# A change to a kernel

A Trainium2 kernel in raw Bass for eight cores. Each change is traced through the code before it is run; then its result is given, and at the end why.

## The inputs

From the reference program:

~~~python
D_MODEL = 1024
BATCH = 8
SEQ = 4096
DEPTH = 1
D_MIX = D_MODEL
D_CONV = D_MIX // 2
D_RNN = D_MIX - D_CONV
N_RNN_HEADS = 8
RNN_HEAD_DIM = D_RNN // N_RNN_HEADS
CONV_WIDTH = 31
RNN_CONV_WIDTH = 4
RG_C = 8.0
D_FF = ((8 * D_MODEL // 3 + 127) // 128) * 128
N_SUBLAYERS = 3
MACARON_W = 0.5
EPS = 1e-6
kernel_name = "hymba_style_conformer_rglru_macaron_adaln_block"
def setup_inputs(seed: int = 0) -> dict:
    key = jax.random.key(seed)
    ks = jax.random.split(key, 32)
    f32 = jnp.float32
    L = DEPTH
    nrm = lambda k, shape, s: jax.random.normal(k, shape, f32) * s
    gain = lambda k, shape: 1.0 + 0.05 * jax.random.normal(k, shape, f32)
    a0 = jax.random.uniform(ks[20], (L, D_RNN), f32, 0.9, 0.999)
    s = a0 ** (1.0 / RG_C)
    lru_lambda = jnp.log(s) - jnp.log1p(-s)
    return {
        "x": jax.random.normal(ks[0], (BATCH, SEQ, D_MODEL), f32),
        "c": jax.random.normal(ks[1], (BATCH, D_MODEL), f32),
        "w_mod": nrm(ks[2], (L, D_MODEL, 3 * N_SUBLAYERS * D_MODEL), 0.5 * D_MODEL ** -0.5),
        "b_mod": nrm(ks[3], (L, 3 * N_SUBLAYERS * D_MODEL), 0.02),
        "g_ffn1": gain(ks[4], (L, D_MODEL)),
        "w_ffn1_in": nrm(ks[5], (L, D_MODEL, 2 * D_FF), D_MODEL ** -0.5),
        "w_ffn1_out": nrm(ks[6], (L, D_FF, D_MODEL), D_FF ** -0.5),
        "g_mix": gain(ks[7], (L, D_MODEL)),
        "w_in": nrm(ks[8], (L, D_MODEL, 2 * D_CONV + 2 * D_RNN), D_MODEL ** -0.5),
        "conv_w": nrm(ks[9], (L, CONV_WIDTH, D_CONV), CONV_WIDTH ** -0.5),
        "conv_b": nrm(ks[10], (L, D_CONV), 0.02),
        "ln_g": gain(ks[11], (L, D_CONV)),
        "ln_b": nrm(ks[12], (L, D_CONV), 0.02),
        "rnn_conv_w": nrm(ks[13], (L, RNN_CONV_WIDTH, D_RNN), RNN_CONV_WIDTH ** -0.5),
        "rnn_conv_b": nrm(ks[14], (L, D_RNN), 0.02),
        "w_a": nrm(ks[15], (L, N_RNN_HEADS, RNN_HEAD_DIM, RNN_HEAD_DIM), RNN_HEAD_DIM ** -0.5),
        "b_a": nrm(ks[16], (L, D_RNN), 0.02),
        "w_i": nrm(ks[17], (L, N_RNN_HEADS, RNN_HEAD_DIM, RNN_HEAD_DIM), RNN_HEAD_DIM ** -0.5),
        "b_i": nrm(ks[18], (L, D_RNN), 0.02),
        "lru_lambda": lru_lambda,
        "w_out": nrm(ks[19], (L, D_MIX, D_MODEL), D_MIX ** -0.5),
        "g_ffn2": gain(ks[21], (L, D_MODEL)),
        "w_ffn2_in": nrm(ks[22], (L, D_MODEL, 2 * D_FF), D_MODEL ** -0.5),
        "w_ffn2_out": nrm(ks[23], (L, D_FF, D_MODEL), D_FF ** -0.5),
        "w_fmod": nrm(ks[24], (D_MODEL, 2 * D_MODEL), 0.5 * D_MODEL ** -0.5),
        "b_fmod": nrm(ks[25], (2 * D_MODEL,), 0.02),
        "g_final": gain(ks[26], (D_MODEL,)),
    }
~~~

## The kernel

This version passes the check below. Parts that the changes do not touch are left out, as marked.

~~~python
import numpy as np
import concourse.bass as bass
import concourse.mybir as mybir
from contextlib import ExitStack
from concourse.bass_utils import run_bass_kernel_spmd
F32 = mybir.dt.float32
BF16 = mybir.dt.bfloat16
AF = mybir.ActivationFunctionType
ALU = mybir.AluOpType
D = 1024
DFF = 2816
SEQ = 4096
T = 512
# ... lines 14 to 16 left out
FC = 22
HK = 11
# ... lines 19 to 32 left out
M_SH1, M_SC1, M_GT1, M_SH2, M_SC2, M_GT2, M_SH3, M_SC3, M_GT3, M_SHF, M_SCF = range(0, 88, 8)
B11, B21, B22, T1, T2, T3, T4 = range(7)
NS = 8
US, OS = 66, 32
NB = 4
WSLOTS = 8
# ... lines 39 to 53 left out
ROWS = {0: [M_GT1], 1: [M_SC2, M_SH2, M_GT2], 2: [M_SC3], 3: [M_SH3], 4: [M_GT3], 5: [M_SCF], 6: [M_SHF]}
# ... lines 55 to 59 left out
        self.at = {}
# ... lines 61 to 63 left out
    def then_inc(self, sig, key, by=1):
        if self.ins is None:
            sig.n += by
            sig.at[key] = sig.n
        else:
            self.ins.then_inc(sig.sem, by)
        return self
# ... lines 71 to 74 left out
    def wait_ge(self, sig, key):
        if self.h is None:
            return
        v = sig.at[key]
        if self.met.get(sig, 0) < v:
            self.met[sig] = v
            self.h.wait_ge(sig.sem, v)
    def matmul(self, out, lhsT, rhs, start, stop, more=False):
        return Made(self.h and self.h.matmul(out, lhsT=lhsT, rhs=rhs, start=start, stop=stop, skip_group_check=more))
    def activation(self, out, in_, func, bias=0.0, scale=1.0):
        return Made(self.h and self.h.activation(out=out, in_=in_, func=func, bias=bias, scale=scale))
    def tensor_tensor(self, out, in0, in1, op):
        return Made(self.h and self.h.tensor_tensor(out=out, in0=in0, in1=in1, op=op))
    def stt(self, out, in0, scalar, in1, op0, op1, accum_out=None):
        if accum_out is None:
            return Made(self.h and self.h.scalar_tensor_tensor(out=out, in0=in0, scalar=scalar, in1=in1, op0=op0, op1=op1))
        return Made(self.h and self.h.scalar_tensor_tensor(out=out, in0=in0, scalar=scalar, in1=in1, op0=op0, op1=op1, accum_out=accum_out))
# ... lines 92 to 95 left out
    def tensor_copy(self, out, in_):
        return Made(self.h and self.h.tensor_copy(out=out, in_=in_))
# ... lines 98 to 101 left out
    def dma(self, out, in_):
        return Made(self.h and self.h.dma_start(out=out, in_=in_))
class Ring:
    def __init__(self):
        self.order, self.place, self.over = [], {}, {}
    def take(self, key):
        if key not in self.place:
# ... lines 109 to 111 left out
    def done(self, key, sig, event, slot):
        self.over[key] = (sig, event, slot)
class Norm:
    def __init__(self, key, tile, x, landed, out, scale, shift, before):
        self.key, self.tile, self.x, self.landed, self.out = key, tile, x, landed, out
        self.scale, self.shift, self.before = scale, shift, before
def build_program(n_tiles=SEQ // T):
    nc = bass.Bass("TRN2", target_bir_lowering=False)
    dt_in = lambda name, shape: nc.dram_tensor(name, shape, F32, kind="ExternalInput").ap()
    x_d = dt_in("x", [n_tiles * 512, 2 * T])
# ... lines 122 to 124 left out
    wmod_d = dt_in("wmod", [88 * 128, 1024])
# ... lines 126 to 134 left out
    row = lambda d, n: d[n * 128:(n + 1) * 128, :]
    with ExitStack() as es:
        sb = lambda name, shape, dt=F32: es.enter_context(nc.sbuf_tensor("sb_" + name, shape, dt))
        signal = lambda name: Signal(es.enter_context(nc.semaphore(name)))
        hid_t = sb("hid", [128, 44 * 512], BF16)
        half_t = sb("half", [128, 7 * 2048], BF16)
        slab_t = [sb(f"slab{i}", [128, 2048], BF16)[:] for i in range(WSLOTS)]
# ... lines 142 to 147 left out
        vecs = sb("vecs", [128, NV])[:]
        gates = sb("gates", [128, 8, 128], BF16)[:]
        modr = sb("modr", [128, 88])[:]
        modv = sb("modv", [128, 88])[:]
        gs_t = sb("gs", [128, 32])[:]
        gth_t = sb("gth", [128, 16])[:]
        lam4, lam8 = sb("lam4", [128, 4])[:], sb("lam8", [128, 4])[:]
        bah = sb("bah", [128, 8])[:]
        hst = sb("hst", [128, 4])[:]
        uh = sb("uh", [128, 12])[:]
# ... lines 158 to 164 stand in the diff
        OUTB = (1, 2, 3, 0)
        K = lambda i, n=1: ar_t[:, 1024 * i:1024 * (i + n)]
        h2 = lambda i, e: ar_t[:, 512 * (2 * i + e):512 * (2 * i + e) + 512]
        b1 = lambda i, q: ar_t[:, 256 * (4 * i + q):256 * (4 * i + q) + 256].bitcast(BF16)
        hid = lambda hf, t2, k: hid_t[:, 512 * ((2 * hf + t2) * HK + k):][:, 0:512]
        half = lambda m, k: half_t[:, 2048 * m + 512 * k:][:, 0:512]
        half_row = lambda m: half_t[:, 2048 * m:2048 * m + 2048]
        ga = lambda j: gate_t[:, 512 * (j % 2):][:, 0:512]
        gb = lambda j: gate_t[:, 1024 + 512 * (j % 2):][:, 0:512]
        gc = lambda j: gate_t[:, 2048 + 512 * (j % 2):][:, 0:512]
        ux = lambda n: ux_t[:, (T + 3) * n:(T + 3) * n + T + 3]
        XN2 = [gate_t[:, 0:1024], gate_t[:, 1024:2048], gate_t[:, 2048:3072], ux_t[:, 0:1024]]
        XN = [K(i) for i in range(4)]
# ... lines 178 to 181 left out
        col = lambda t, n: t[:, n:n + 1]
        gs = {M_SC1: gs_t[:, 0:8], M_SC2: gs_t[:, 8:16], M_SC3: gs_t[:, 16:24], M_SCF: gs_t[:, 24:32]}
        gth = {M_GT1: gth_t[:, 0:8], M_GT3: gth_t[:, 8:16]}
        eps_ap, lnh_ap = cst[:, 0:1], cst[:, 1:2]
        s_prod = signal("s_prod")
# ... lines 187 to 189 left out
        s_evict = signal("s_evict")
        s_nact = signal("s_nact")
        s_mact = signal("s_mact")
        s_gate = signal("s_gate")
        s_sums = signal("s_sums")
        s_res = signal("s_res")
        s_ndve = signal("s_ndve")
        s_mdve = signal("s_mdve")
        s_rows = signal("s_rows")
        s_first = signal("s_first")
        s_firsta = signal("s_firsta")
        s_const = signal("s_const")
        slab_in = {q: [signal(f"s_slab{q}{i}") for i in range(WSLOTS)] for q in ("sp", "pl")}
        slab_kept = [signal(f"s_kept{i}") for i in range(WSLOTS)]
        k_in = [signal(f"s_kin{i}") for i in range(18)]
        k_out = [signal(f"s_kout{i}") for i in range(18)]
        x2_in = [signal(f"s_x2in{i}") for i in range(4)]
        x2_out = [signal(f"s_x2out{i}") for i in range(4)]
        cx_in = [signal(f"s_cxin{i}") for i in range(5)]
# ... lines 209 to 214 left out
        ring = Ring()
# ... lines 216 to 218 left out
        summing = lambda s: s in (0, 1, 4)
        by_dve = summing
        up_w = lambda s: "w1i" if s < 4 else "w2i"
# ... lines 222 to 227 stand in the diff
            return Norm((s, "e%d" % p, i), 2 * p + i, xs, x2_in if i else k_in[0:4],
                        [xs[f // 2][:, 512 * (f % 2):512 * (f % 2) + 512] for f in range(8)], M_SCF, M_SHF, None)
        def norms(s):
            out = []
            if s < NS - 1:
                nxt, pr = s + 1, (s + 1) % 4
                msc, msh = (M_SC1, M_SH1) if nxt < 4 else (M_SC3, M_SH3)
                for t2 in range(2):
                    rows_ = ((B11, B21), (T1, B22))[t2]
                    out.append(Norm((s, "f", t2), 2 * pr + t2, XN2 if t2 else XN, x2_in if t2 else k_in[0:4],
# ... lines 238 to 260 left out
        S, DD = [K(12), K(14)], K(16)[:, 0:512].bitcast(BF16)
# ... lines 262 to 324 left out
        def slab_source(key):
# ... lines 326 to 341 left out
            return "pl" if s == 0 else "sp", row((w_src if s == 0 else w_scr)[nm], r + key[2]), 2048
        def kept_place(key):
            kind, s = key[0], key[1]
            if kind == "i":
                return row(w_scr[up_w(s)], key[2])[:, 0:2048]
            if kind == "o":
                w = 512 * (KG[key[3]][1] - KG[key[3]][0])
                return row(w_scr[dn_w(s)], 3 * key[2] + key[3])[:, 0:w]
            nm, r = {"glu": ("win", 4), "ux": ("win", 0), "uy": ("win", 2), "dcw": ("dcw", 0), "wout": ("wout", 0)}[kind]
# ... lines 351 to 358 stand in the diff
            q.wait_ge(sig, event)
            if ("k", old) in kept_at:
                q.wait_ge(slab_kept[n % WSLOTS], old)
        def kept_before(key):
            kind, s = key[0], key[1]
            if kind == "i":
# ... lines 365 to 367 left out
                raw, sums = ("i", base, key[2], 0), ("i", 4 if base else 1, key[2], 1)
# ... lines 369 to 383 left out
        def weight_sums(q, s, j):
            key, src = ("i", s, j, 1), ("i", s, j, 0)
            i, made = ring.place[src] % WSLOTS, slab_t[ring.place[key] % WSLOTS]
            slab_free(q, ring.place[key])
            q.wait_ge(slab_in["pl" if casting(s) else "sp"][i], src)
            blk = lambda n: slab_t[i][:, 512 * n:512 * n + 512]
            out = lambda n: made[:, 512 * n:512 * n + 512]
            a21, a11, a12, a22 = (blk(n) for n in range(4))
            q.tensor_tensor(out(0), a21, a22, ALU.add).then_inc(s_sums, ("s1",) + key)
            q.tensor_tensor(out(2), a11, a21, ALU.subtract)
            q.wait_ge(s_sums, ("s1",) + key)
            q.tensor_tensor(out(1), out(0), a11, ALU.subtract).then_inc(s_sums, ("s2",) + key)
            q.wait_ge(s_sums, ("s2",) + key)
            q.tensor_tensor(out(3), a12, out(1), ALU.subtract).then_inc(s_sums, key)
        def tensor_program(pe):
# ... lines 399 to 401 left out
            def side(name, sig, event):
                b = SIDE[turn[0] % 3]
                turn[0] += 1
                if b in over:
                    pe.wait_ge(*over[b])
                over[b] = (sig, event)
                side_bank[name] = b
                return b
            def slab(key):
                i = ring.take(key)
                who = slab_source(key)[0]
                if who == "dve":
                    pe.wait_ge(s_sums, key)
                else:
                    pe.wait_ge(slab_in[who][i], key)
                return slab_t[i]
            def product(s, j, name, b, m, first):
# ... lines 419 to 422 left out
                w = slab(("i", s, j, part))
                for k in range(4):
                    got = pe.matmul(bank(b), w[:, 128 * (c + k):128 * (c + k) + 128], half(m, k), first and k == 0, k == 3, not first)
                return got
            def p_a(s, j):
                b = XB[j % 3]
                if b in over:
# ... lines 430 to 466 stand in the diff
            def p_e(s, j):
                pe.wait_ge(*copied("c0", s, j))
                product(s, j, "S4", ZB, B22, False).then_inc(s_prod, ("e", s, j))
            def first_sums(t2, b):
                pe.wait_ge(s_first, ("d", t2))
                pe.matmul(bank(b), ones, DD[:, 0:512], True, False)
# ... lines 473 to 483 stand in the diff
                            w = slab(("i", 0, j, 0))
                            for e in range(2):
# ... lines 486 to 491 stand in the diff
                        pe.wait_ge(s_firsta if e else s_first, ("raw", 0, j, e))
                        for k in range(8):
                            pe.wait_ge(s_firsta, ("h0", 1, k))
# ... lines 495 to 510 stand in the diff
                for u in range(8):
                    if t == GLU[u]:
                        c, i = divmod(u, 2)
                        w = slab(("glu", p, c))
                        o = side((p, "gg", u), s_mact, (p, "gg", u))
                        pe.wait_ge(s_nact, ((BESIDE[p] - 1, "m", i), "h", 7))
                        for k in range(8):
                            got = pe.matmul(bank(o), w256(w, k, 128), hb(i, k), k == 0, k == 7)
                        got.then_inc(s_mix, (p, "gg", u))
                        o = side((p, "gv", u), s_mdve, (p, "u", u))
                        for k in range(8):
                            got = pe.matmul(bank(o), w256(w, k, 0), hb(i, k), k == 0, k == 7)
# ... lines 523 to 525 left out
                for k_ in range(8):
                    c, n = divmod(k_, 2)
                    if t == RUN[k_]:
                        w = slab(("ux", p, c // 2))
                        o = side((p, "ux", k_), s_mact, (p, "ux", k_))
                        for k in range(8):
                            got = pe.matmul(bank(o), w256(w, k, 128 * (c % 2)), hb(n, k), k == 0, k == 7)
# ... lines 533 to 574 left out
                for u in range(16):
                    if t == COUT[u]:
# ... lines 577 to 582 left out
                        for k in range(8):
                            rhs = yc_tile(i, k) if k < 4 else yr_tile(2 * (k - 4) + i)
                            got = pe.matmul(bank(o), w256(w, k, 128 * e), rhs, k == 0, k == 7)
# ... lines 586 to 598 left out
            for s in range(NS):
                for j in range(first_j(s), FC):
                    at[0] = slot_of(s, 3 * j)
# ... lines 602 to 607 left out
                    slot(s, 3 * j + 1)
                    p_c(s, j)
# ... lines 610 to 615 stand in the diff
                last = s == NS - 1
                blocks = [(fc, t2, e, slice(0, T)) for fc in range(4) for t2 in range(2) for e in range(2)]
# ... lines 618 to 620 left out
                for o, (fc, t2, e, cs) in enumerate(blocks):
                    b = OUTB[o % 4]
                    pe.wait_ge(*over[b])
                    over[b] = (s_res, (s, o))
                    n = 0
                    for g, (k0, k1) in enumerate(KG):
                        w, nk = slab(("o", s, fc, g)), k1 - k0
                        for hf in range(2):
                            for k in range(k0, k1):
                                if o == 0:
# ... lines 631 to 635 left out
                                    if n == 21:
                                        pe.wait_ge(s_gate, ("hd", s, FC - 1))
                                        pe.wait_ge(s_gate, ("hb", s, FC - 1))
                                if n == 11:
                                    slot(s, US + 2 * o)
                                got = pe.matmul(bank(b), w[:, 128 * ((hf if e == 0 else 3 - hf) * nk + k - k0):][:, 0:128], hid(hf, t2, k), n == 0, n == 21)
                                n += 1
                    got.then_inc(s_out, (s, o))
                    slot(s, US + 2 * o + 1)
                    if last or o % 4 == 3:
                        if not last or e == 1:
                            for g in range(3):
                                ring.done(("o", s, fc, g), s_out, (s, o), at[0])
# ... lines 649 to 656 stand in the diff
        cx = lambda c: (K(11), K(15), half_row(T2).bitcast(F32), half_row(T3).bitcast(F32), half_row(T4).bitcast(F32))[c % 5]
        def final_pe(pe, i, side):
            o = side(("end", i), s_nact, ("end", i, "ln"))
            pe.wait_ge(s_ndve, ("end", i, "d"))
            pe.matmul(bank(o), ones, DD[:, 0:512], True, False)
            pe.matmul(bank(o), ones, DD[:, 512:1024], False, True).then_inc(s_stat, ("end", i))
        def final_act(act, i):
            for f, d in ((0, 0), (1, 1), (2, 1), (3, 1)):
                act.wait_ge(s_res, (NS - 1, 8 * i + 2 * f + 1))
                if f == 0:
                    act.wait_ge(s_ndve, (chain[-1].key, "d") if i == 0 else ("end", 0, "d"))
# ... lines 668 to 680 left out
        def final_dve(dve, i):
# ... lines 682 to 689 left out
            dve.tensor_tensor(DD, S[0], S[1], ALU.add).then_inc(s_ndve, ("end", i, "d"))
            dve.wait_ge(s_nact, ("end", i, "r"))
            for f in range(4):
                dve.tensor_tensor(two(final_x[i][f]), two(final_x[i][f]), twice(rbuf, 512), ALU.mult).then_inc(s_ndve, ("end", i, "x", f))
        def scalar_program(act):
            def u_copies(s, j):
                b = XB[j % 3]
                act.wait_ge(s_prod, ("a", s, j))
                if j > first_j(s):
                    act.wait_ge(s_evict, ("ga", s, j - 1))
# ... lines 700 to 706 stand in the diff
                    act.wait_ge(s_gate, ("hb", s, j - 2))
                elif s > 0 and all_norms[s - 1][3] is not None:
                    if all_norms[s - 1][3].key[1][0] == "e":
                        for f in range(4):
                            act.wait_ge(x2_out[f], (all_norms[s - 1][3].key, f))
                    act.wait_ge(s_nact, (all_norms[s - 1][3].key, "h", 7))
# ... lines 713 to 725 stand in the diff
            def first_act():
                act.wait_ge(s_crow, "in")
                act.activation(K(17), K(17), AF.Silu).then_inc(s_firsta, "crow")
                for t2 in range(2):
                    x, land = (XN2, x2_in) if t2 else (XN, k_in)
                    for f, d in ((0, 0), (1, 1), (2, 1), (3, 1)):
                        act.wait_ge(land[f], ("x", t2, f))
                        if f > 1:
                            act.wait_ge(s_first, ("s%d" % (f - 1), t2))
                        elif t2 and f == 0:
                            act.wait_ge(s_first, ("d", 0))
                        act.activation(S[d], x[f], AF.Square).then_inc(s_firsta, ("sq", t2, f))
                    r = rbuf
# ... lines 739 to 745 stand in the diff
                        act.wait_ge(s_vecs, "in")
# ... lines 747 to 778 stand in the diff
                for u in range(8):
                    if t == GLU[u] + 1:
# ... lines 781 to 783 left out
                        act.activation(h2(13, u % 2), bank(side_bank[p, "gg", u]), AF.Tanh, 0.0, 0.5).then_inc(s_mact, (p, "gg", u))
# ... lines 785 to 905 left out
        def vector_program(dve):
# ... lines 907 to 914 left out
            def one_less(p, b):
                dve.wait_ge(s_mact, (p, "a2", b, 1))
                dve.tensor_scalar(K(14, 2), K(14, 2), 1.0, ALU.subtract, -1e-18, ALU.min).then_inc(s_mdve, (p, "m1", b))
            def copies(s, j, name):
                if name == "c0":
                    dve.wait_ge(s_prod, ("b", s, j))
                    dve.wait_ge(s_gate, ("hb", s, j - 2))
                    dve.tensor_copy(gc(j), bank(ZB)).then_inc(s_gate, ("c0", s, j))
                else:
                    dve.wait_ge(s_prod, ("c", s, j))
                    dve.wait_ge(s_gate, ("hb", s, j - 2))
                    dve.tensor_copy(gb(j), bank(XB[j % 3])).then_inc(s_gate, ("gb0", s, j))
            def hide_b(s, j):
# ... lines 928 to 939 stand in the diff
                    t2, fc, e = o // 8, o // 2 % 4, o % 2
                    x, land, key = final_x[t2][fc], k_in[4 + 4 * t2 + fc], (s, t2, fc)
                else:
                    i = 4 + 2 * (fc % 2) + t2
                    x, land, key = K(i), k_in[i], (s, t2, fc)
                g, b = gth[M_GT1 if s < 4 else M_GT3], OUTB[o % 4]
                dve.wait_ge(s_out, (s, o))
                dve.wait_ge(land, key)
                dve.wait_ge(s_rows, ("half", M_GT1 if s < 4 else M_GT3))
                v = x[:, 512 * e:512 * e + 512]
                dve.stt(v, bank(b), col(g, 2 * fc + e), v, ALU.mult, ALU.add).then_inc(s_res, (s, o))
            def mod_row(m, q, buf):
                dve.stt(buf, buf, 1.0, K(17), ALU.mult, ALU.mult, col(modr, m + q)).then_inc(s_rows, ("r", m + q))
# ... lines 953 to 964 left out
            def late_rows(s, t):
                rows_ = [(m, q) for m in ROWS.get(s, []) for q in range(8)]
# ... lines 967 to 973 left out
            def first_dve():
# ... lines 975 to 987 left out
                def x_sums(t2):
# ... lines 989 to 991 left out
                    dve.wait_ge(s_first, ("s1", t2))
                    dve.tensor_tensor(S[0], S[0], S[1], ALU.add).then_inc(s_first, ("s2", t2))
                    dve.wait_ge(s_firsta, ("sq", t2, 3))
                    dve.wait_ge(s_first, ("s2", t2))
                    if t2:
                        dve.wait_ge(s_stat, ("x", 0))
                    dve.tensor_tensor(DD, S[0], S[1], ALU.add).then_inc(s_first, ("d", t2))
                def x_scale(t2):
                    x = XN2 if t2 else XN
                    dve.wait_ge(s_firsta, ("r", t2))
# ... lines 1002 to 1013 stand in the diff
                x_scale(0)
                for q in range(2, 8):
# ... lines 1016 to 1048 stand in the diff
                    dve.tensor_tensor(half_row(o), half_row(a), half_row(b), ALU.subtract).then_inc(sig, key(i))
            def first_hide(n):
# ... lines 1051 to 1057 stand in the diff
                    if t == GLU[u] + 1:
                        dve.wait_ge(s_mact, (p, "gg", u))
                        dve.wait_ge(s_mix, (p, "gv", u))
                        if u >= 2:
                            dve.wait_ge(ut_out[u % 2], (p, u - 2))
                        dve.stt(b1(12, u % 2), h2(13, u % 2), 1.0, bank(side_bank[p, "gv", u]), ALU.add, ALU.mult).then_inc(s_mdve, (p, "u", u))
# ... lines 1064 to 1177 left out
            for s in range(NS):
                j0 = first_j(s)
                for j in range(j0, FC):
# ... lines 1181 to 1187 left out
                    elif by_dve(s):
                        weight_sums(dve, s, j + 1)
# ... lines 1190 to 1192 left out
                    slot(s, 3 * j + 1)
                    if j > j0:
                        hide_b(s, j - 1)
# ... lines 1196 to 1201 stand in the diff
                add_x(s, FC - 1)
                hide_b(s, FC - 1)
                hide_a(s, FC - 1)
                for o in range(16):
# ... lines 1206 to 1209 left out
                    if s < NS - 1 and by_dve(s + 1) and o == 15:
                        weight_sums(dve, s + 1, 0)
# ... lines 1212 to 1214 left out
        ROW0 = lambda s: 3 * NB + 8 if s == 0 else 5 if s in MIXER else 0
        def sync_program(sp, ahead):
            def first_loads():
                sp.dma(vecs, vecs_d[:, :]).then_inc(s_vecs, "in", 16)
# ... lines 1219 to 1232 stand in the diff
                if who != "sp":
                    return
                i = n % WSLOTS
                slab_free(sp, n)
                for old in kept_before(key):
                    sp.wait_ge(slab_kept[ring.place[old] % WSLOTS], old)
                sp.dma(slab_t[i][:, 0:w], src).then_inc(slab_in["sp"][i], key, 16)
            def keep(key):
                i = ring.place[key] % WSLOTS
# ... lines 1242 to 1287 left out
            def load_res(s, t2, f):
# ... lines 1289 to 1294 left out
                else:
# ... lines 1296 to 1302 left out
                    else:
                        sp.wait_ge(s_first, ("hid", 1, NB - 1))
                if s >= 4:
                    sp.wait_ge(*stored_mix[tile, f])
                sp.dma(K(i), row(x_d if s < 4 else xm_d, 4 * tile + f)).then_inc(k_in[i], (s, t2, f), 16)
            def rows_in(s, t):
                rows_ = [(m, q) for m in ROWS.get(s, []) for q in range(8)]
                n = t - ROW0(s)
                if 0 <= n < len(rows_):
                    m, q = rows_[n]
                    if n >= 4:
# ... lines 1314 to 1320 stand in the diff
                    else:
                        sp.wait_ge(s_nact, (all_norms[s - 1][0].key, "h", 7))
                    sp.dma(K(n % 4), row(wmod_d, m + q)).then_inc(k_in[n % 4], ("row", m + q), 16)
# ... lines 1324 to 1407 left out
        def pool_program(pool, ahead):
            def cast(n):
                key = ring.order[n]
                who, src, w = slab_source(key)
                if who != "pl":
                    return
                i = n % WSLOTS
                slab_free(pool, n)
                pool.dma(slab_t[i][:, 0:w], src).then_inc(slab_in["pl"][i], key, 16)
# ... lines 1417 to 1441 left out
            def slot(s, t):
# ... lines 1443 to 1456 left out
                if s == 1 and t == 40:
                    pool.dma(gates, gates_d[:, :].rearrange("p (c n) -> p c n", c=8)).then_inc(s_gates, "in", 16)
                for w in range(4):
                    n = all_norms[s][w]
                    if n is not None and n.key[1][0] == "e":
                        for f in range(4):
                            if t == min(US + NORM_AT[s][w] + 9 + (f + 1) // 2, US + OS - 1):
# ... lines 1464 to 1476 stand in the diff
                    slot(s, t)
            for i in range(2):
                for f in range(4):
                    pool.wait_ge(s_nact, ("end", i, "h", 2 * f + 1))
                    pool.dma(row(y_d, 4 * (2 * 3 + i) + f), final_x[i][f]).then_inc(k_out[4 + 4 * i + f], ("end", i, f), 16)
# ... lines 1482 to 1506 left out
    col = lambda v, n: f(v).reshape(n, 128).T
    x = f(inputs["x"]); c = f(inputs["c"])
    S = n_tiles * T
# ... lines 1510 to 1592 left out
~~~

## The check

Each version is built for the chip and then run in the instruction-level simulator with its race detector on. The run must end, and the outputs must be finite and agree with the reference within bounds. A version can fail by a data race, a semaphore race, a deadlock, NaN or inf, wrong values, a read of memory that it has not written, or a refusal by the build. The simulator fills memory that was never written with NaN and refuses most reads of bytes that still belong to an earlier tile. The race detector takes semaphore waits and drains, with what follows from them, as order. Queue order serves between TensorE's matmuls and transposes, except in the row-tile case below; on another engine it does not order a compute instruction's write after an earlier compute instruction's read, whatever the distance. It also counts as data races, when nothing orders them, two engines on one PSUM bank and 32-partition quadrant, reads included; two matmuls from different row tiles of one tiling mode into one bank and quadrant; and two Pool instructions in which different Q7 cores both read or both write the same 16 partitions, the cores being counted from each operand's start partition. A wait on an engine's compute instruction covers its earlier compute instructions. Most reads of SBUF or PSUM bytes last written under another tensor's name are refused, padding included.

## Change 1, to the kernel above

~~~diff
--- before.py
+++ after.py
@@ -158,7 +158,7 @@
         cst = sb("cst", [128, 2])[:]
         row_gs = sb("row_gs", [128, 16])[:]
         sh16 = sb("sh16", [128, 8], BF16)[:]
-        bias_t = sb("bias", [128, 2 * NB])[:]
+        bias_t = sb("bias", [128, 2 * FC])[:]
         ps_t = es.enter_context(nc.psum_tensor("ps", [128, 8, T], F32))
         bank = lambda b: ps_t[:, b, :]
         XB, ZB, YB, SIDE = (0, 1, 2), 3, 4, (5, 6, 7)
@@ -222,6 +222,7 @@
         dn_w = lambda s: "w1o" if s < 4 else "w2o"
         first_j = lambda s: NB if s == 0 else 0
         by_vector = lambda s, j: mixer_of(s) is not None and 3 * j in BURST
+        summed = lambda s, i: (s_ndve, ("t", s - 1, i)) if s else (s_first, ("t", i))
         copied = lambda name, s, j: (s_gate if by_vector(s, j) else s_evict, (name, s, j))
         def end_norm(s, p, i):
             xs = XN2 if i else XN
@@ -351,8 +352,6 @@
             return row(w_scr[nm], r + key[2])
         def slab_free(q, n):
             if n < WSLOTS:
-                if n >= NB:
-                    q.wait_ge(s_rows, ("r", M_SH1 + n))
                 return
             old = ring.order[n - WSLOTS]
             sig, event, _ = ring.over[old]
@@ -430,37 +429,30 @@
                     pe.wait_ge(*over[b])
                 over[b] = (s_gate, ("hd", s, j))
                 if j == first_j(s):
-                    if s == 0:
-                        pe.wait_ge(s_first, "t")
-                        pe.wait_ge(s_firsta, ("h", 1, 7))
-                    else:
+                    if s > 0:
                         pe.wait_ge(s_nact, ((s - 1, "f", 0), "h", 7))
                         pe.wait_ge(s_nact, ((s - 1, "f", 1), "h", 7))
                 product(s, j, "A11", b, B11, True).then_inc(s_prod, ("a", s, j))
             def p_f(s, j):
-                if s > 0:
-                    pe.wait_ge(s_ndve, ("t", s - 1, 2))
+                pe.wait_ge(*summed(s, 2))
                 pe.wait_ge(*copied("gb0", s, j))
                 product(s, j, "S3", XB[j % 3], T3, False).then_inc(s_prod, ("f", s, j))
                 ring.done(("i", s, j, 1), s_prod, ("f", s, j), at[0])
             def p_b(s, j):
                 if ZB in over:
                     pe.wait_ge(*over[ZB])
-                if s > 0:
-                    pe.wait_ge(s_ndve, ("t", s - 1, 0))
+                pe.wait_ge(*summed(s, 0))
                 over[ZB] = (s_gate, ("z", s, j))
                 product(s, j, "S1", ZB, T1, True).then_inc(s_prod, ("b", s, j))
             def p_d(s, j):
                 pe.wait_ge(s_evict, ("y", s, j))
                 product(s, j, "A12", YB, B21, False).then_inc(s_prod, ("d", s, j))
             def p_c(s, j):
-                if s > 0:
-                    pe.wait_ge(s_ndve, ("t", s - 1, 1))
+                pe.wait_ge(*summed(s, 1))
                 pe.wait_ge(s_evict, ("y", s, j))
                 product(s, j, "S2", XB[j % 3], T2, False).then_inc(s_prod, ("c", s, j))
             def p_g(s, j):
-                if s > 0:
-                    pe.wait_ge(s_ndve, ("t", s - 1, 3))
+                pe.wait_ge(*summed(s, 3))
                 pe.wait_ge(s_gate, ("c", s, j))
                 product(s, j, "A22", XB[j % 3], T4, False).then_inc(s_prod, ("g", s, j))
                 ring.done(("i", s, j, 0), s_prod, ("g", s, j), at[0])
@@ -473,11 +465,9 @@
                 pe.matmul(bank(b), ones, DD[:, 512:1024], False, True).then_inc(s_stat, ("x", t2))
             def first_columns():
                 first_sums(0, 7)
-                for js in ((0, 1, 2), (3,)):
+                for js in ((0, 1), (2, 3)):
                     if 3 in js:
-                        first_sums(1, 6)
                         pe.wait_ge(s_firsta, ("ln", 0))
-                        pe.wait_ge(s_firsta, ("ln", 1))
                     for k in range(8):
                         pe.wait_ge(s_firsta, ("h0", 0, k))
                         for j in js:
@@ -486,6 +476,9 @@
                                 got = pe.matmul(bank(2 * j + e), up_block(w, k, e), h0(0, k), k == 0, k == 7)
                                 if k == 7:
                                     got.then_inc(s_prod, ("first", 0, j, e))
+                pe.wait_ge(s_first, ("raw", 0, 0, 0))
+                first_sums(1, 0)
+                pe.wait_ge(s_firsta, ("ln", 1))
                 for j in range(NB):
                     w = slab(("i", 0, j, 0))
                     for e in range(2):
@@ -495,16 +488,18 @@
                             got = pe.matmul(bank(2 * j + e), up_block(w, k, e), h0(1, k), k == 0, k == 7)
                         got.then_inc(s_prod, ("first", 1, j, e))
                         over[2 * j + e] = (s_firsta if e else s_first, ("raw", 1, j, e))
+                for j in range(NB):
+                    shifts(j, 3 * NB - 1)
+            def shifts(j, t):
+                w = slab(("i", 0, j, 0))
                 pe.wait_ge(s_rows, "sh16")
-                pe.wait_ge(*over[SIDE[0]])
-                for j in range(NB):
-                    w = slab(("i", 0, j, 0))
-                    for e in range(2):
-                        for k in range(8):
-                            got = pe.matmul(bank(SIDE[0])[:, 2 * j + e:2 * j + e + 1], up_block(w, k, e), sh16[:, k:k + 1], k == 0, k == 7)
-                    ring.done(("i", 0, j, 0), s_prod, ("bias",), 3 * NB - 1)
-                got.then_inc(s_prod, ("bias",))
-                over[SIDE[0]] = (s_first, "bias")
+                o = side(("shift", j), s_gate, ("shift", j))
+                for e in range(2):
+                    for k in range(8):
+                        got = pe.matmul(bank(o)[:, e:e + 1], up_block(w, k, e), sh16[:, k:k + 1], k == 0, k == 7)
+                got.then_inc(s_prod, ("shift", j))
+                if j < NB:
+                    ring.done(("i", 0, j, 0), s_prod, ("shift", j), t)
             def mixer_slot(p, t):
                 hb = lambda n, k: b1(8 + 2 * n + k // 4, k % 4)
                 w256 = lambda w, k, o: w[:, 256 * k + o:256 * k + o + 128]
@@ -610,6 +605,8 @@
                     if j > first_j(s):
                         p_g(s, j - 1)
                     slot(s, 3 * j + 2)
+                    if s == 0:
+                        shifts(j, at[0])
                     p_e(s, j)
                 at[0] = slot_of(s, US)
                 p_f(s, FC - 1)
@@ -649,8 +646,11 @@
             for i in range(2):
                 final_pe(pe, i, side)
         side_bank = {}
-        h0 = lambda t2, k: hid_t[:, 512 * (22 + 8 * t2 + k):][:, 0:512]
+        h0 = lambda t2, k: half(((B11, B21), (T1, B22))[t2][k // 4], k % 4)
         up_block = lambda w, kc, e: w[:, 128 * ((1 + kc // 4 if e == 0 else 3 * (kc // 4)) * 4 + kc % 4):][:, 0:128]
+        sh_place = lambda q: ((K(13), k_in[13]), (K(15), k_in[15]), (half_row(T2).bitcast(F32), cx_in[2]), (half_row(T3).bitcast(F32), cx_in[3]),
+                              (half_row(T4).bitcast(F32), cx_in[4]), (K(13), k_in[13]), (K(15), k_in[15]),
+                              (hid_t[:, 512 * 4:512 * 8].bitcast(F32), cx_in[0]))[q]
         raw = lambda t2, j, e: h2(4 + 4 * t2 + j, e)
         yc_tile = lambda i, c: b1(9 + i, c)
         yr_tile = lambda k: b1(13, k) if k < 4 else b1(8, k - 4)
@@ -700,7 +700,9 @@
                 act.activation(bank(YB), bank(b), AF.Copy).then_inc(s_evict, ("y", s, j))
             def silu_b(s, j):
                 act.wait_ge(s_gate, ("z", s, j))
-                act.activation(gb(j), gb(j), AF.Silu).then_inc(s_evict, ("gb1", s, j))
+                if s == 0:
+                    act.wait_ge(s_gate, ("shift", j))
+                act.activation(gb(j), gb(j), AF.Silu, 0.0 if s else col(bias_t, 2 * j)).then_inc(s_evict, ("gb1", s, j))
             def copy_c(s, j):
                 act.wait_ge(s_prod, ("b", s, j))
                 if j - 2 >= first_j(s):
@@ -713,13 +715,15 @@
                 elif s > 0 and all_norms[s - 1][1] is not None:
                     act.wait_ge(s_nact, (all_norms[s - 1][1].key, "h", 7))
                 elif s == 0:
-                    act.wait_ge(s_firsta, ("h", 1, 7))
+                    act.wait_ge(s_firsta, ("h0", 1, 7))
                 act.activation(gc(j), bank(ZB), AF.Copy).then_inc(s_evict, ("c0", s, j))
             def silu_a(s, j):
                 act.wait_ge(s_prod, ("d", s, j))
                 if j - 2 >= first_j(s):
                     act.wait_ge(s_gate, ("hd", s, j - 2))
-                act.activation(ga(j), bank(YB), AF.Silu).then_inc(s_evict, ("ga", s, j))
+                if s == 0:
+                    act.wait_ge(s_gate, ("shift", j))
+                act.activation(ga(j), bank(YB), AF.Silu, 0.0 if s else col(bias_t, 2 * j)).then_inc(s_evict, ("ga", s, j))
             def copy_b(s, j):
                 act.wait_ge(s_prod, ("c", s, j))
                 act.activation(gb(j), bank(XB[j % 3]), AF.Copy).then_inc(s_evict, ("gb0", s, j))
@@ -739,7 +743,7 @@
                     act.wait_ge(s_stat, ("x", t2))
                     if t2:
                         act.wait_ge(s_first, ("x", 0, 3))
-                    act.activation(r, bank(7 - t2), AF.Ln, eps_ap, 1.0 / D).then_inc(s_firsta, ("ln", t2))
+                    act.activation(r, bank(0 if t2 else 7), AF.Ln, eps_ap, 1.0 / D).then_inc(s_firsta, ("ln", t2))
                     act.wait_ge(s_firsta, ("ln", t2))
                     act.activation(r, r, AF.Exp, 0.0, -0.5).then_inc(s_firsta, ("r", t2))
                     if t2 == 0:
@@ -747,32 +751,23 @@
                         act.activation(lam4, vecs[:, V_LAM:V_LAM + 4], AF.Exp, 0.0, -1.0).then_inc(s_firsta, "lam0")
                         act.wait_ge(s_firsta, "lam0")
                         act.activation(lam4, lam4, AF.Ln, 1.0).then_inc(s_firsta, "lam")
+                    for f in range(8):
+                        act.wait_ge(s_first, ("x", t2, f // 2))
+                        act.wait_ge(s_rows, ("sc1", f))
+                        act.activation(h0(t2, f), x[f // 2][:, 512 * (f % 2):][:, 0:512], AF.Copy, 0.0, col(row_gs, f)).then_inc(s_firsta, ("h0", t2, f))
                     if t2 == 0:
-                        for f in range(8):
-                            act.wait_ge(s_first, ("x", t2, f // 2))
-                            act.wait_ge(s_rows, ("sc1", f))
-                            act.activation(h0(t2, f), x[f // 2][:, 512 * (f % 2):][:, 0:512], AF.Copy, 0.0, col(row_gs, f)).then_inc(s_firsta, ("h0", t2, f))
-                for f in range(8):
-                    act.wait_ge(s_first, ("x", 1, f // 2))
-                    act.activation(h0(1, f), XN2[f // 2][:, 512 * (f % 2):][:, 0:512], AF.Copy, 0.0, col(row_gs, f)).then_inc(s_firsta, ("h0", 1, f))
+                        for j in range(2):
+                            raw_copy(0, j)
+                for j in range(2, NB):
+                    raw_copy(0, j)
                 for j in range(NB):
-                    act.wait_ge(s_prod, ("first", 0, j, 1))
-                    act.activation(raw(0, j, 1), bank(2 * j + 1), AF.Copy).then_inc(s_firsta, ("raw", 0, j, 1))
-                act.wait_ge(s_rows, ("v", M_SH1))
-                act.wait_ge(s_rows, ("v", M_SC1))
-                affine = [(t2, f) for t2 in range(2) for f in range(8)]
-                for n, (t2, f) in enumerate(affine):
-                    rows_ = ((B11, B21), (T1, B22))[t2]
-                    x = XN2 if t2 else XN
-                    act.activation(half(rows_[f // 4], f % 4), x[f // 2][:, 512 * (f % 2):][:, 0:512], AF.Identity,
-                                   col(modv, M_SH1 + f), col(gs[M_SC1], f)).then_inc(s_firsta, ("h", t2, f))
-                    if n % 4 == 1:
-                        j = n // 4
-                        act.wait_ge(s_prod, ("first", 1, j, 1))
-                        act.activation(raw(1, j, 1), bank(2 * j + 1), AF.Copy).then_inc(s_firsta, ("raw", 1, j, 1))
+                    raw_copy(1, j)
+            def raw_copy(t2, j):
+                act.wait_ge(s_prod, ("first", t2, j, 1))
+                act.activation(raw(t2, j, 1), bank(2 * j + 1), AF.Copy).then_inc(s_firsta, ("raw", t2, j, 1))
             def first_gate(n):
                 t2, j = divmod(n, NB)
-                act.wait_ge(s_first, "bias")
+                act.wait_ge(s_gate, ("shift", j))
                 act.wait_ge(s_first, ("raw", t2, j, 0))
                 act.activation(raw(t2, j, 0), raw(t2, j, 0), AF.Silu, col(bias_t, 2 * j)).then_inc(s_firsta, ("silu", t2, j))
             def mixer_slot(p, t):
@@ -928,12 +923,18 @@
                 hf, k = divmod(j, HK)
                 dve.wait_ge(s_evict, ("gb1", s, j))
                 dve.wait_ge(s_gate, ("c", s, j))
-                dve.tensor_tensor(hid(hf, 1, k), gc(j), gb(j), ALU.mult).then_inc(s_gate, ("hb", s, j))
+                if s == 0:
+                    dve.stt(hid(hf, 1, k), gc(j), col(bias_t, 2 * j + 1), gb(j), ALU.add, ALU.mult).then_inc(s_gate, ("hb", s, j))
+                else:
+                    dve.tensor_tensor(hid(hf, 1, k), gc(j), gb(j), ALU.mult).then_inc(s_gate, ("hb", s, j))
             def hide_a(s, j):
                 hf, k = divmod(j, HK)
                 dve.wait_ge(s_prod, ("g", s, j))
                 dve.wait_ge(s_evict, ("ga", s, j))
-                dve.tensor_tensor(hid(hf, 0, k), bank(XB[j % 3]), ga(j), ALU.mult).then_inc(s_gate, ("hd", s, j))
+                if s == 0:
+                    dve.stt(hid(hf, 0, k), bank(XB[j % 3]), col(bias_t, 2 * j + 1), ga(j), ALU.add, ALU.mult).then_inc(s_gate, ("hd", s, j))
+                else:
+                    dve.tensor_tensor(hid(hf, 0, k), bank(XB[j % 3]), ga(j), ALU.mult).then_inc(s_gate, ("hd", s, j))
             def add_out(s, o):
                 fc, t2, e = o // 4, o // 2 % 2, o % 2
                 if s == NS - 1:
@@ -1002,12 +1003,18 @@
                     for f in range(4):
                         dve.tensor_tensor(two(x[f]), two(x[f]), twice(rbuf, 512), ALU.mult).then_inc(s_first, ("x", t2, f))
                 def sc_row(q):
-                    n = 4 + q % 4
                     dve.wait_ge(s_firsta, "crow")
-                    dve.wait_ge(slab_in["sp"][n], ("row", M_SC1 + q))
-                    mod_row(M_SC1, q, slab_t[n].bitcast(F32))
+                    dve.wait_ge(k_in[4 + q], ("row", M_SC1 + q))
+                    mod_row(M_SC1, q, K(4 + q))
                     dve.wait_ge(s_rows, ("r", M_SC1 + q))
                     dve.stt(col(row_gs, q), col(modr, M_SC1 + q), col(row_gs, 8 + q), col(vecs, V_G1 + q), ALU.add, ALU.mult).then_inc(s_rows, ("sc1", q))
+                def sh_row(q):
+                    buf, land = sh_place(q)
+                    dve.wait_ge(land, ("row", M_SH1 + q))
+                    mod_row(M_SH1, q, buf)
+                def raw_copy(t2, j):
+                    dve.wait_ge(s_prod, ("first", t2, j, 0))
+                    dve.tensor_copy(raw(t2, j, 0), bank(2 * j)).then_inc(s_first, ("raw", t2, j, 0))
                 x_sums(0)
                 sc_row(0)
                 sc_row(1)
@@ -1016,33 +1023,37 @@
                     sc_row(q)
                 dve.wait_ge(s_rows, ("sc1", 7))
                 dve.tensor_copy(gs[M_SC1], row_gs[:, 0:8]).then_inc(s_rows, ("v", M_SC1))
+                raw_copy(0, 0)
                 x_sums(1)
+                raw_copy(0, 1)
                 x_scale(1)
-                for j in range(NB):
-                    dve.wait_ge(s_prod, ("first", 0, j, 0))
-                    dve.tensor_copy(raw(0, j, 0), bank(2 * j)).then_inc(s_first, ("raw", 0, j, 0))
+                raw_copy(0, 2)
+                raw_copy(0, 3)
                 dve.wait_ge(s_firsta, "lam")
                 dve.tensor_scalar(lam8, lam4, -8.0, ALU.mult).then_inc(s_rows, "lam8a")
                 dve.wait_ge(s_rows, "lam8a")
                 dve.tensor_scalar(lam4, lam4, -4.0, ALU.mult).then_inc(s_rows, "lam8")
-                for q in range(8):
-                    n = 4 + q % 4
-                    dve.wait_ge(slab_in["sp"][n], ("row", M_SH1 + q))
-                    mod_row(M_SH1, q, slab_t[n].bitcast(F32))
+                for q in range(5):
+                    sh_row(q)
+                dve.wait_ge(s_firsta, ("h0", 1, 7))
+                token_sums("t0", 0)
+                token_sums("t0", 1)
+                raw_copy(1, 0)
+                for q in range(5, 8):
+                    sh_row(q)
                 mod_vector(M_SH1)
                 dve.wait_ge(s_rows, ("m", M_SH1))
                 dve.tensor_copy(sh16, modv[:, M_SH1:M_SH1 + 8]).then_inc(s_rows, "sh16")
+                for j in range(1, NB):
+                    raw_copy(1, j)
+                weight_sums(dve, 0, NB)
                 for j in range(NB):
-                    dve.wait_ge(s_prod, ("first", 1, j, 0))
-                    dve.tensor_copy(raw(1, j, 0), bank(2 * j)).then_inc(s_first, ("raw", 1, j, 0))
-                weight_sums(dve, 0, NB)
-                dve.wait_ge(s_firsta, ("h", 1, 7))
-                token_sums("t0", 0)
-                token_sums("t0", 1)
-                dve.wait_ge(s_prod, ("bias",))
-                dve.tensor_copy(bias_t, bank(SIDE[0])[:, 0:2 * NB]).then_inc(s_first, "bias")
+                    shift_copy(j)
+            def shift_copy(j):
+                dve.wait_ge(s_prod, ("shift", j))
+                dve.tensor_copy(bias_t[:, 2 * j:2 * j + 2], bank(side_bank["shift", j])[:, 0:2]).then_inc(s_gate, ("shift", j))
             def token_sums(name, n):
-                sig, key = (s_first, lambda i: "t" if i == 3 else (name, i)) if name == "t0" else (s_ndve, lambda i: ("t", name, i))
+                sig, key = (s_first, lambda i: ("t", i)) if name == "t0" else (s_ndve, lambda i: ("t", name, i))
                 for i, (o, a, b) in list(enumerate(((T1, T1, B11), (T2, B22, T1), (T3, T2, B11), (T4, B21, T2))))[2 * n:2 * n + 2]:
                     if i:
                         dve.wait_ge(sig, key(0 if i == 1 else 1))
@@ -1051,7 +1062,7 @@
                 t2, j = divmod(n, NB)
                 dve.wait_ge(s_firsta, ("silu", t2, j))
                 dve.wait_ge(s_firsta, ("raw", t2, j, 1))
-                dve.wait_ge(s_first, "bias")
+                dve.wait_ge(s_gate, ("shift", j))
                 dve.stt(hid(0, t2, j), raw(t2, j, 1), col(bias_t, 2 * j + 1), raw(t2, j, 0), ALU.add, ALU.mult).then_inc(s_first, ("hid", t2, j))
             def mixer_slot(p, t):
                 for u in range(8):
@@ -1196,6 +1207,8 @@
                     if by_vector(s, j):
                         copies(s, j, "gb0")
                     slot(s, 3 * j + 2)
+                    if s == 0:
+                        shift_copy(j)
                     if j > j0:
                         hide_a(s, j - 1)
                 add_z(s, FC - 1)
@@ -1219,14 +1232,15 @@
                 sp.dma(K(17), crow_d[:, :]).then_inc(s_crow, "in", 16)
                 for f in range(4):
                     sp.dma(XN[f], row(x_d, f)).then_inc(k_in[f], ("x", 0, f), 16)
-                for n, m in enumerate([M_SC1 + q for q in range(8)] + [M_SH1 + q for q in range(8)]):
-                    i = 4 + n % 4
-                    if n == 4:
-                        for f in range(4):
-                            sp.dma(XN2[f], row(x_d, 4 + f)).then_inc(x2_in[f], ("x", 1, f), 16)
-                    if n >= 4:
-                        sp.wait_ge(s_rows, ("r", (M_SC1 + n - 4) if n < 12 else (M_SH1 + n - 12)))
-                    sp.dma(slab_t[i].bitcast(F32), row(wmod_d, m)).then_inc(slab_in["sp"][i], ("row", m), 16)
+                for q in range(8):
+                    sp.dma(K(4 + q), row(wmod_d, M_SC1 + q)).then_inc(k_in[4 + q], ("row", M_SC1 + q), 16)
+                for f in range(4):
+                    sp.dma(XN2[f], row(x_d, 4 + f)).then_inc(x2_in[f], ("x", 1, f), 16)
+                for q in range(8):
+                    buf, land = sh_place(q)
+                    if q in (5, 6):
+                        sp.wait_ge(s_rows, ("r", M_SH1 + q - 5))
+                    sp.dma(buf, row(wmod_d, M_SH1 + q)).then_inc(land, ("row", M_SH1 + q), 16)
             def bring(n):
                 key = ring.order[n]
                 who, src, w = slab_source(key)
@@ -1314,7 +1328,6 @@
                         a, b = rows_[n - 4]
                         sp.wait_ge(s_rows, ("r", a + b))
                     elif s == 0:
-                        sp.wait_ge(s_firsta, ("h", 0, 7))
                         sp.wait_ge(s_firsta, ("h0", 0, 7))
                     elif all_norms[s - 1][2] is not None:
                         sp.wait_ge(s_nact, (all_norms[s - 1][2].key, "h", 7))
@@ -1464,13 +1477,10 @@
                                 store_end(n, f, w % 2)
             pool.wait_ge(s_vecs, "in")
             first = [n for n in ahead.get(-1, [])]
-            for n in first[:NB]:
-                if n == 1:
-                    pool.wait_ge(k_in[3], ("x", 0, 3))
-                elif n > 1:
-                    pool.wait_ge(s_rows, ("r", M_SC1 + (1, 4)[n - 2]))
-                cast(n)
-            for n in first[NB:]:
+            paced = [None, (k_in[4], ("row", M_SC1)), (k_in[6], ("row", M_SC1 + 2)), (k_in[8], ("row", M_SC1 + 4)), (x2_in[1], ("x", 1, 1)), (k_in[13], ("row", M_SH1))]
+            for i, n in enumerate(first):
+                if i < len(paced) and paced[i]:
+                    pool.wait_ge(*paced[i])
                 cast(n)
             for s in range(NS):
                 for t in range(3 * first_j(s), US + OS):
~~~

### Trace

1. The hunks in order:
- `bias_t` grows from 8 to 44 fp32 columns.
- `summed` is added.
- `slab_free` loses its row wait for n >= NB.
- `p_a`, `p_f`, `p_b`, `p_c`, `p_g` get new waits on `s_first ("t", i)` in sublayer 0.
- `first_columns` uses groups (0,1),(2,3), puts the second statistic in bank 0, and calls a new `shifts`, which takes side banks 5, 6, 7.
- The main PE loop calls `shifts(j, at[0])`.
- `h0` moves from `hid_t` into `half_t`, and `sh_place` names staging buffers.
- ACT: `silu_a` and `silu_b` take a bias, `copy_c` waits `("h0", 1, 7)`, Ln reads bank 0, the affine pass goes, and `raw_copy` appears.
- DVE: `hide_a` and `hide_b` add the bias, `sc_row` reads K(4+q), `sh_row` reads `sh_place`, `first_dve` is reordered, `shift_copy` is added, and the `token_sums` keys change.
- SP and Pool: row loads move to K(4..11) and `sh_place`, a wait is dropped in `rows_in`, and cast pacing changes.

2. `bias_t` grows by 36*4 = 144 bytes per partition. That is small, so no sum is needed. Column 2j+1 at j = 21 is 43, inside 44.

3. `slab_free`: does dropping the `("r", M_SH1 + n)` wait expose slabs 4..7? That wait guarded rows staged in `slab_t[i]`. The new SP loop stages none there, so its reason is gone with it.

4. Is the bias algebra right? `up_block` at e = 0 picks blocks 1 and 2, and at e = 1 blocks 0 and 3. `weight_sums` names the blocks a21, a11, a12, a22, so e = 0 is the (a11, a12) row and e = 1 the (a21, a22) row. The columns 2j and 2j+1 reach `silu_a`/`silu_b` and `hide_a`/`hide_b` respectively. A [128,1] bias and a [128,1] scalar are legal for ACTIVATE and for `stt`. The arithmetic is consistent.

5. Bank 0 for the second statistic. PE runs `pe.wait_ge(s_first, ("raw", 0, 0, 0))` before `first_sums(1, 0)`, so DVE's read of bank 0 is done. Then `pe.wait_ge(s_firsta, ("ln", 1))` covers ACT's read before group (1,0) starts. Bank 7 in group (2,3) is covered by `("ln", 0)`. Is there a cycle? DVE's `raw_copy(0, 0)` needs only group (0,1). ACT's `raw_copy(0, 0..1)` needs the same group. `x_sums(1)` follows on DVE, and PE gets `("d", 1)`. None closes.

6. `shifts` for j = 0..3 uses banks 5, 6, 7, 5. Bank 5 waits `over[5] = (s_firsta, ("raw", 1, 2, 1))`; 6 and 7 wait the j = 3 copies. The fourth waits `s_gate ("shift", 0)`, made by `shift_copy(0)` after `weight_sums(dve, 0, NB)`. That needs only the cast of `("i", 0, 4, 0)`, and its slot index is below 8 if the first takes are slabs 0..5. The middle trip j = 12 takes the next side bank after `p_g(0, 11)`, and the last, j = 21, likewise.

7. Staging rows in K(4..11). `raw(0, j, e)` is K(4+j) and `raw(1, j, e)` is K(8+j). DVE waits `s_rows ("r", M_SC1 + q)` for every q before `raw_copy(0, 0)`. ACT waits `("sc1", f)` for all eight before its own copies. Both overwrites are ordered. The tile K(13) is reused at q = 5 after `("r", M_SH1)` and K(15) at q = 6 after `("r", M_SH1 + 1)`. The `hid_t` window of q = 7 is columns 2048..4095, blocks k = 4..7 of hf 0, t2 0. Those are first written by `hide_a(0, 4)`, behind PE matmuls that waited `"sh16"`. Where `rbuf` lives is left out, so whether it meets K(13) or K(15) cannot be said.

8. The new `h0` in `half_t`. `h0(1, k)` for k = 0..3 is `half(T1, k)`, and for k = 4..7 is `half(B22, k - 4)`. Who reads T1? PE does, in group (1, j): `got = pe.matmul(bank(2 * j + e), up_block(w, k, e), h0(1, k), k == 0, k == 7)` for four j and two e. That makes 8 passes over T1. Before the change these reads came from `hid_t` blocks 30..37, which `token_sums` never touches. Now who writes T1 next?

9. `token_sums("t0", 0)`, trip i = 0, has (o, a, b) = (T1, T1, B11), so `dve.tensor_tensor(half_row(o), half_row(a), half_row(b), ALU.subtract)` overwrites all 2048 columns of T1 in place. `if i:` skips the inner wait on that trip. What does DVE hold before it? The lines are:
`for q in range(5): sh_row(q)`
`dve.wait_ge(s_firsta, ("h0", 1, 7))`
`token_sums("t0", 0)`
`token_sums("t0", 1)`
`raw_copy(1, 0)`
The first DVE wait on any `("first", 1, j, e)` is inside `raw_copy(1, 0)`, after both calls.

10. Can another wait carry the order? ACT's `("h0", 1, 7)` has behind it `s_stat ("x", 1)`, which PE issues before the first matmul of group (1, 0). DVE's `raw_copy(0, 3)` waits `("first", 0, 3, 0)`, also earlier on PE. The `sh_row` waits for q = 0..4 are DMA landings; their SP issues have no PE wait. So nothing orders any group-1 read of T1 before the subtraction. PE itself waits for `("h0", 1, k)` with the same ACT instructions, so it begins group (1, 0) as those land. At ("h0", 1, 7) DVE may start at once, while the groups j = 1, 2, 3 still have T1 to read. They even wait on `("raw", 0, 2, 1)`, an ACT copy issued after `("h0", 1, 7)`. So j = 2 and 3 cannot have been read by then, and the subtraction is free to land first. TensorE queue order alone cannot help across engines; the Trainium skill's architecture page says engines run in parallel and meet only through semaphores.

11. The consequence: the unordered pair is PE read against DVE write on `half_t` columns 6144..8191. Values would also go wrong, since j = 2, 3 at t2 = 1 would multiply B12 − B11 in place of B12. The detector's finding comes with the access, ahead of the output comparison.

12. Remaining places. T2, T3, T4 staging: `mod_row(M_SH1, 2..4)` writes them on DVE, then `token_sums` i = 1, 2, 3 waits `s_first ("t", 0)` or `("t", 1)`, DVE instructions later than those rows, so that overwrite is covered. PE's `summed(s, i)` waits cover the T reads. `silu_a(0, j)` now waits `("shift", j)`, while DVE's `hide_b(0, j-1)` precedes `shift_copy(j)`. The ACT loop order is left out, so a cycle there is neither shown nor excluded.

13. Weighing: the T1 overwrite stands on every schedule as an unordered pair, very early in the run and before sublayer 0's main loop. The possible cycle in ACT order is unseen and would bite later if it existed in the simulator. The forecast is a data race between the `token_sums("t0", 0)` write of T1 and the group-1 matmuls reading `h0(1, 0..3)`, with wrong values as its shadow.

Verdict before the run: it fails with a data race (chance of passing: 4 in 100).

### Result

The version failed with a data race.

~~~text
RaceCondition: Single-core race (core 0)
WRITE(sb_half) without proper synchronization with prior op READ(sb_half) which is PE instruction #93, but this WRITE is only synchronized with PE instructions through #68.
Prior Instruction I-2564 :  PE Matmult out=[dt.float32@ps_set+1536:[[4096, 128], [1, 512]]] in=[dt.bfloat16@sb_half_set+6144:[[14336, 128], [1, 512]], dt.bfloat16@sb_slab1_set:[[2048, 128], [1, 128]]] start_tensor_calc=True stop_tensor_calc=False tile_size=(128, 128) tile_position=(0, 0) 
Current Instruction I-18572 : DVE TensorTensor out=[dt.bfloat16@sb_half_set+6144:[[14336, 128], [1, 2048]]] in=[dt.bfloat16@sb_half_set+6144:[[14336, 128], [1, 2048]], dt.bfloat16@sb_half_set:[[14336, 128], [1, 2048]]] op=AluOpType.subtract  update:S[s_first]++1
~~~

## Trying a fix

Steps 9 and 10 found this. PE #93 is group (1, 1), e = 1, k = 0: bank 3, sb_slab1, T1 at offset 6144. #68 is the second statistic's last matmul. I-18572 is trip i = 0. DVE must wait for ("first", 1, NB - 1, 1).

~~~diff
--- before.py
+++ after.py
@@ -1037,4 +1037,5 @@
                     sh_row(q)
                 dve.wait_ge(s_firsta, ("h0", 1, 7))
+                dve.wait_ge(s_prod, ("first", 1, NB - 1, 1))
                 token_sums("t0", 0)
                 token_sums("t0", 1)
~~~

The last group-1 matmul follows every read of T1 on PE, so its count orders the subtraction. No cycle closes in the printed lines: group 1 waits only for the statistic, h0 and the raw(0) copies, which need nothing that DVE issues later; sh16 is needed only after group 1. The left-out ACT slot order around silu_a, whose new wait on the shift could close a cycle, and the left-out place of rbuf remain the main risks. Chance of passing: 77 in 100.

The patched version passed the check.

The pass confirms that the wait on `("first", 1, NB - 1, 1)` closes the race and that no deadlock follows in the simulator; the patched version was not run on a chip. The patch cures the fault. It gives up the overlap of both `token_sums` calls, and of the DVE work behind them, with the group-1 matmuls. The `("h0", 1, 7)` wait kept above it is now implied, since PE waited for it. The printed lines show no second place to mend.

## Why change 1 failed

A buffer may be rewritten in place only after its last earlier reader, not merely after its producer. The rule comes from the Trainium skill's architecture page: engines run in parallel and meet only through semaphores. Matmuls still to come could read B12 − B11 on a chip too (not run). In the kernel before, `h0` lay in `hid_t`, which the sums do not touch, and the sums followed DVE's copies into `raw(1, j, 0)`.

The trace in hindsight. The forecast was right, and steps 9 and 10 decided it.

Three steps hold a false sentence:
- Step 1: "`p_a`, `p_f`, `p_b`, `p_c`, `p_g` get new waits on `s_first ("t", i)`". `p_a` gets none; it loses `pe.wait_ge(s_first, "t")` and the `("h", 1, 7)` wait.
- Step 8: "these reads came from `hid_t` blocks 30..37". The T1 reads, k = 0..3, came from blocks 30..33.
- Step 10: "They even wait on `("raw", 0, 2, 1)`", said of j = 1, 2, 3. That wait stands before j = 2, e = 1; the matmuls of j = 1 and of j = 2, e = 0 run ahead of it. The conclusion that the T1 reads are unordered stands: reads of j = 2, e = 1 and of j = 3 still come after ACT's `("h0", 1, 7)`.

Steps 7 (`rbuf`) and 12 (ACT loop order) rested on left-out lines. Step 6 hedged its slab numbers. The patched version keeps those lines and passes, so the doubts about `rbuf` and a cycle are settled for the simulator. The wrong values of step 11 go with the same repair.

To carry over. When an operand moves into a buffer that a later step rewrites in place, check that the rewrite is ordered, directly or through other waits, after the last reader of the operand, not only after its producer.
